# A change to a kernel

A Trainium2 kernel in raw Bass. Each change is traced through the code before it is run; then its result is given, and at the end why.

## The inputs

From the reference program:

~~~python
D_MODEL = 1024
BATCH = 1
SEQ = 256
DEPTH = 1
GRID_W = 64
CTX_LEN = 256
FNET_DIM = 512
FNET_GROUPS = 4
FNET_GROUP_DIM = FNET_DIM // FNET_GROUPS
HG_DIM = 512
HG_HEADS = 4
HG_HEAD_DIM = HG_DIM // HG_HEADS
HG_CHUNK = 16
D_FF = 2816
CONV_K = 3
N_MOD = 6
EPS = 1e-6
OFF_FNET = 0
OFF_Q = OFF_FNET + FNET_DIM
OFF_FF = OFF_Q + HG_DIM
OFF_FB = OFF_FF + HG_DIM
OFF_I = OFF_FB + HG_DIM
OFF_G = OFF_I + HG_DIM
OFF_GA = OFF_G + HG_DIM
OFF_GB = OFF_GA + D_MODEL
IN_DIM = OFF_GB + D_MODEL
N_MEM = 256
MIX_WIDTH = D_MODEL
POOL_WIDTH = MIX_WIDTH // 2
POOL_GROUPS = 4
POOL_GROUP_DIM = POOL_WIDTH // POOL_GROUPS
POOL_WINDOWS = (2, 4, 8, 16)
GLA_VALUE_WIDTH = MIX_WIDTH - POOL_WIDTH
GLA_KEY_WIDTH = GLA_VALUE_WIDTH // 2
GLA_HEADS = 4
GLA_DK = GLA_KEY_WIDTH // GLA_HEADS
GLA_DV = GLA_VALUE_WIDTH // GLA_HEADS
GLA_GATE_RANK = 16
GLA_GATE_NORMALIZER = 16.0
GLA_CHUNK = 64
OFF_Q_2 = POOL_WIDTH
OFF_K = OFF_Q_2 + GLA_KEY_WIDTH
OFF_V = OFF_K + GLA_KEY_WIDTH
def setup_inputs(seed=0):
    out = dict(first_inputs(seed))
    for name, value in second_inputs(seed + 1).items():
        if name != "x":
            out[name + "_2"] = value
    return out
def setup_inputs(seed=0):
    import zlib
    import numpy as np
    out = dict(_drawn_inputs(seed))
    spreads = {}
    factors = {'ctx': 3.802,
     'c_ctx': 3.253,
     'hg_lb': 8.0,
     'hg_onorm_g': 3.762,
     'ffn_conv_b': 7.614,
     'gk_b_2': 3.334,
     'gla_norm_w_2': 2.92,
     'norm_xattn_w_2': 8.0,
     'norm_mem_w_2': 6.968,
     'ffn_conv_b_2': 45.449,
     'norm_ffn_w_2': 8.0}
    for name, (base, spread) in spreads.items():
        noise = np.random.default_rng([zlib.crc32(name.encode()), seed]).standard_normal(out[name].shape)
        drawn = base * np.exp(spread * noise) if base else spread * noise
        out[name] = jnp.asarray(drawn.astype(out[name].dtype))
    for name, factor in factors.items():
        out[name] = (out[name] * factor).astype(out[name].dtype)
    return out
~~~

## The kernel

This version passes the check below. Parts that the changes do not touch are left out, as marked.

~~~python
import numpy as np
import concourse.bass as bass
from concourse import mybir
from contextlib import ExitStack
F32 = mybir.dt.float32
F32R = mybir.dt.float32r
U8 = mybir.dt.uint8
ALU = mybir.AluOpType
ACT = mybir.ActivationFunctionType
AX = mybir.AxisListType.X
KT = 8
L = 256
NFF = 22
RAW = 4
# ... lines 15 to 21 stand in the diff
VOFF = {}
_at = 0
for _n, _w in VEC:
    VOFF[_n] = _at
# ... lines 26 to 33 left out
class Queues:
    def __init__(self):
        self.ops = {e: [] for e in ("sync", "pe", "act", "dve", "pool")}
        self.count = {}
        self.marks = []
    def op(self, engine, fn, *after, signal=True):
        waits = {}
        def add(t):
            if t is None:
                return
            if isinstance(t, list):
                for x in t:
                    add(x)
            else:
                waits[t[0]] = max(waits.get(t[0], 0), t[1])
# ... lines 49 to 54 left out
        self.ops[engine].append((waits, fn, (engine, 1) if signal else None))
        return token
    def mark(self, name):
        self.marks.append((name, len(self.ops["pe"])))
    def dma(self, engine, sem, out, src, *after):
        self.count[sem] = self.count.get(sem, 0) + 16
        self.op(engine, lambda e: e.dma_start(out, src), *after, signal=False)
        waits, fn, _ = self.ops[engine][-1]
        self.ops[engine][-1] = (waits, fn, (sem, 16))
        return (sem, self.count[sem])
    def run(self, engine, eng, sems):
        seen = {}
        for waits, fn, inc in self.ops[engine]:
            for s, v in sorted(waits.items()):
                if seen.get(s, 0) < v:
                    eng.wait_ge(sems[s], v)
# ... lines 71 to 76 left out
        self.bufs, self.n, self.last = bufs, 0, [[] for _ in bufs]
    def take(self):
        i = self.n % len(self.bufs)
        self.n += 1
        last = self.last[i]
        assert last is not None, "a buffer is taken before it is given back"
        self.last[i] = None
        return i, self.bufs[i], last
    def give(self, i, *tokens):
        self.last[i] = list(tokens)
# ... lines 87 to 93 left out
    def load_more(self, upto=None):
        while self.plan is not None and self.loaded < (len(self.plan) if upto is None else upto):
            j = self.loaded
            if j >= RAW and j - RAW not in self.raw_free:
                return
            name, n, k0, k1, _ = self.plan[j]
            self.tok_load[j] = self.q.dma(
                "sync", f"w{j % RAW}", self.raw[:, j % RAW, 0:(k1 - k0) * 128],
                self.dram[name][n, :, k0 * 128:k1 * 128], self.raw_free.get(j - RAW))
            self.loaded += 1
# ... lines 104 to 127 left out
    def use(self, name, n, k0=0, k1=None, where="pool"):
        k1 = WEIGHTS[name][0] if k1 is None else k1
        i = len(self.used)
        self.used.append((name, n, k0, k1, where))
        if self.plan is None:
            z = self.hi[:, 0, :].rearrange("p (k n) -> p k n", k=8)
            return i, z, z, [], []
        assert self.plan[i] == self.used[i]
        self.load_more()
        self.split_more()
        s = self.hl_index[i] % HL
        hi = self.hi[:, s, :].rearrange("p (k n) -> p k n", k=8)
        lo = self.lo[:, s, :].rearrange("p (k n) -> p k n", k=8)
        return i, hi, lo, [self.tok_split[i][0]], [self.tok_split[i][1]]
# ... lines 142 to 145 left out
def emit(q, W, D, M, banks):
    op = q.op
    lin_ring = Ring(banks[0:4])
    aux_ring = Ring(banks[4:8])
    sq_ring = Ring([M["sq"][:, i, :] for i in range(2)])
    ht_ring = Ring([M["ht"][:, i, :] for i in range(2)])
    rs_ring = Ring([M["rstd"][:, :]])
    vec, ident, ones, cst = M["vec"], M["ident"], M["ones"], M["cst"]
    xT = M["xT"]
    def col(name, i=0, n=1):
        return vec[:, VOFF[name] + i:VOFF[name] + i + n]
    def pe(fn, *after, signal=False):
        return op("pe", fn, *after, signal=signal)
    def mm(out, lhsT, rhs, start, stop, *after, signal=False, share=False):
        return op("pe", lambda e: e.matmul(out, lhsT, rhs, start=start, stop=stop, skip_group_check=share),
                  *after, signal=signal)
    def act(out, in_, func, *after, **kw):
        return op("act", lambda e: e.activation(out, in_, func, **kw), *after)
    def tt(out, a, b, alu, *after, eng="dve"):
        return op(eng, lambda e: e.tensor_tensor(out, a, b, alu), *after)
    def ts(out, a, s1, s2, o1, o2, *after, eng="dve"):
        if o2 is None:
            return op(eng, lambda e: e.tensor_scalar(out, a, s1, None, o1), *after)
        return op(eng, lambda e: e.tensor_scalar(out, a, s1, s2, o1, o2), *after)
    def stt(out, a, s, b, o1, o2, *after):
        return op("dve", lambda e: e.scalar_tensor_tensor(out=out, in0=a, scalar=s, in1=b, op0=o1, op1=o2),
                  *after)
    def copy(out, a, *after, eng="dve"):
        return op(eng, lambda e: e.tensor_copy(out, a), *after)
    def memset(ap, v, *after, eng="dve"):
        return op(eng, lambda e: e.memset(ap, v), *after)
    def halves(hi, lo, src, *after, eng="dve", src2=None):
        a = act(hi, src, ACT.Copy, *after)
        b = tt(lo, src if src2 is None else src2, hi.bitcast(F32), ALU.subtract, a, *after, eng=eng)
        return [a, b]
    def lin(name, n, ps, xh, xl, x_tok, bank_free, k0=0, k1=None, first=True, last=True, where="pool"):
        k1 = WEIGHTS[name][0] if k1 is None else k1
        i, wh, wl, t_hi, t_lo = W.use(name, n, k0, k1, where)
        for k in range(k0, k1):
            a, z = first and k == k0, last and k == k1 - 1
            mm(ps, wh[:, k - k0, :], xh(k), a, False, t_hi, x_tok(k)[:1], bank_free if a else None)
            mm(ps, wl[:, k - k0, :], xh(k), False, False, t_lo)
# ... lines 188 to 196 stand in the diff
                ps = banks_[m // 2][:, (m % 2) * 256:(m % 2) * 256 + 256]
                for k4 in range(4):
                    k = 4 * half + k4
                    first, last = k == 0, k == KT - 1
                    mm(ps, xh(k, m), wh[:, k4, :], first and m % 2 == 0, False, t_hi, x_tok(k),
                       frees[m // 2] if first else None, share=True)
                    mm(ps, xh(k, m), wl[:, k4, :], False, False, t_lo, share=True)
                    t = mm(ps, xl(k, m), wh[:, k4, :], False, last, signal=m == count - 1 and k4 == 3, share=True)
            W.done(i, t)
        return t
    class Stats:
        def __init__(self, count, n):
            self.b, self.ps, self.free = aux_ring.take()
            self.count, self.n, self.i = count, n, 0
        def add(self, src, *after):
            s, sq, free = sq_ring.take()
            t = act(sq[:, 0:self.n], src, ACT.Square, free, *after)
            self.i += 1
            last = self.i == self.count
            m = mm(self.ps[:, 0:self.n], ones[:, :], sq[:, 0:self.n], self.i == 1, last, t, t_ones,
                   self.free if self.i == 1 else None, signal=True)
            sq_ring.give(s, m)
            self.t = m
            return t
        def add2(self, src, src2, after, after2):
            s, sq, free = sq_ring.take()
            act(sq[:, 0:L], src, ACT.Square, free, after)
            t = act(sq[:, L:2 * L], src2, ACT.Square, after2)
            self.i += 1
# ... lines 226 to 233 stand in the diff
            r, rs, free = rs_ring.take()
            t = act(rs[:, 0:self.n], self.ps[:, 0:self.n], ACT.Sqrt, self.t, t_cst, free,
                    scale=scale, bias=cst[:, eps_col:eps_col + 1])
            aux_ring.give(self.b, t)
            t = op("dve", lambda e: e.reciprocal(rs[:, 0:self.n], rs[:, 0:self.n]), t)
            return r, rs[:, 0:self.n], t
    def rcol_at(rs, t_rs, out):
        b, ps, free = aux_ring.take()
        for m in range(2):
            t = pe(lambda e, m=m: e.transpose(ps[:, m * 128:m * 128 + 128], rs[:, m * 128:m * 128 + 128], ident[:, :]),
                   t_rs, t_id, free, signal=True)
        t_misc["rcol"] = copy(out, ps[:, 0:256:128], t)
        aux_ring.give(b, t_misc["rcol"])
    t_misc = {}
    t_cb = []
    mod, amul = M["mod"], M["amul"]
    cb, cbx, junk, ada_buf = M["cb"], M["cbx"], M["junk"], M["ada_buf"]
    slot_free = {}
    def ada_load(engine, j, slot):
        t_misc["load", j] = (slot, q.dma(engine, f"a{slot}", ada_buf[:, slot, :], D["adaT"][j, :, :],
                                         slot_free.get(slot)))
    def ada_sum(j, who, out, c_rows, *after):
        slot, t = t_misc["load", j]
        t = op("dve", lambda e: e.tensor_tensor_reduce(out, ada_buf[:, slot, :], c_rows, 1.0, 0.0, ALU.mult,
# ... lines 258 to 285 stand in the diff
        if j >= end:
            return
        ada_at[0] += 1
        slot = t_misc["load", j][0]
        t = ada_sum(j, 0, ada_buf[:, slot, :], cb[:, :])
        if j + 2 < end:
            ada_load("sync", j + 2, slot)
        t_misc["ada"] = t
        if j % 8 == 7:
            t_misc["mod", j // 8] = tt(mod[:, j - 7:j + 1, 0], mod[:, j - 7:j + 1, 0], col("ada_b", j - 7, 8),
# ... lines 296 to 314 stand in the diff
    t_cst = memset(cst[:, 1:2], 1.0)
    def lb(h):
# ... lines 317 to 386 stand in the diff
    a0, a1 = col("hg_lb", 0, 4), col("hg_lb", 4, 4)
    t = tt(lbs[:, 0:4], a0, a1, ALU.max, t_vec)
    t0 = tt(lbs[:, 4:8], a0, lbs[:, 0:4], ALU.subtract, t)
    t1 = tt(lbs[:, 8:12], a1, lbs[:, 0:4], ALU.subtract, t)
    t = act(lbs[:, 4:12], lbs[:, 4:12], ACT.Exp, t0, t1)
    t2 = tt(lbs[:, 0:4], lbs[:, 4:8], lbs[:, 8:12], ALU.add, t, t1)
# ... lines 393 to 401 stand in the diff
        return hcl[:, k, 0:L]
    def ht_(k):
        return hc_tok[k]
    q.mark("w_in")
    f, kk, V = M["f"], M["kk"], M["V"]
    t_f = {}
    for j in range(8):
        d, h = j // 4, j % 4
        b, ps, free = lin_ring.take()
        t = lin("w_in", IN_FF + j, ps[:, :], lambda k: hch[:, k, :], lambda k: hcl[:, k, :], ht_, free)
        s, sg, fs = sq_ring.take()
# ... lines 413 to 419 stand in the diff
        ada_step()
    t_k = t_f[1, 3]
    for n in range(2):
        (ba, pa, fa), (bb, pb, fb) = lin_ring.take(), lin_ring.take()
        t = lin_tok("w_in_t", 2 + n, [pa, pb], lambda k, m: hch[:, k, m * 128:m * 128 + 128],
                    lambda k, m: hcl[:, k, m * 128:m * 128 + 128], ht_, [fa, fb])
        for i, (b, ps) in enumerate(((ba, pa), (bb, pb))):
            t_V = act(V[:, 2 * i:2 * i + 2, n * 256:n * 256 + 256], ps[:, :].rearrange("p (m n) -> p m n", m=2),
                      ACT.Copy, t)
            lin_ring.give(b, t_V)
# ... lines 430 to 436 stand in the diff
        op("dve", lambda e, h=h: e.tensor_tensor_scan(
            suf[:, 0, h, 254::-1], f[:, 1, 0, h, 255:0:-1], one255, 1.0, ALU.mult, ALU.mult), t_f[0, h], t_one)
        t_suf = op("dve", lambda e, h=h: e.tensor_tensor_scan(
            suf[:, 1, h, 1:256], f[:, 1, 1, h, 0:255], one255, 1.0, ALU.mult, ALU.mult), t_f[1, h], t_one)
    t_kc = [tt(kk[:, 1, d, :, :], kk[:, 1, d, :, :], suf[:, d, :, :], ALU.mult, t_suf, t_k) for d in range(2)]
    q.mark("q")
    qx, Q2 = M["qx"], M["Q2"]
    for h in range(4):
        b, ps, free = lin_ring.take()
# ... lines 446 to 455 left out
    q.mark("ctxS")
    t_kcT = []
    for d in range(2):
        for s_ in range(2):
            b, ps, free = aux_ring.take()
            for h in range(4):
# ... lines 462 to 468 stand in the diff
    for d in range(2):
        b, ps, free = aux_ring.take()
        for h in range(4):
            for s_ in range(2):
                t = mm(ps[:, h * 128:h * 128 + 128], kcT[:, d, s_, h, :], V[:, 2 + s_, h * 128:h * 128 + 128],
                       s_ == 0, s_ == 1, t_kcT, t_V, free, signal=True)
# ... lines 475 to 477 left out
    gab, Gs, FN, t_gab = M["gab"], M["Gs"], M["FN"], {}
    def fill_gate(j):
        b, ps, free = lin_ring.take()
        t = lin("w_in", IN_GA + j, ps[:, 0:L], hx, hxl, ht_, free)
        t_gab[j] = act(gab[:, j, :], ps[:, 0:L], ACT.Sigmoid, t, t_S0_pe, t_misc["diag"])
        lin_ring.give(b, t_gab[j])
# ... lines 484 to 497 stand in the diff
            + [lambda j=j: fill_gate(j) for j in range(16)])
    def fillers(n):
        for _ in range(n):
            if fill:
                fill.pop(0)()
    A, Tt, mask = M["A"], M["T"], M["mask"]
# ... lines 504 to 518 left out
        b, ps, free = aux_ring.take()
# ... lines 520 to 534 left out
    t_upd, t_tot = [t_Q, t_ks], t_k
    for level in range(7):
        s = 1 << level
        for st_ in range(2):
            b, ps, free = aux_ring.take()
            for h in range(4):
# ... lines 541 to 544 left out
                t_sc = mm(block_cols(out, s, 0), kx[:, 1, h, tile], block_cols(Q2[:, 0, h, tile], s, 0),
                          True, True, signal=h == 3)
# ... lines 547 to 555 left out
        for buf, odd, tx, to in ((Q2[:, 1], 1, T[0], 0), (Q2[:, 0], 0, T[1], 1),
                                 (kx[:, 0], 0, T[0], 1), (kx[:, 1], 1, T[1], 0)):
# ... lines 558 to 562 left out
        t_upd, t_tot = u, tn
    T = tots(7)
    t_A2 = []
    for st_ in range(2):
        b, ps, free = aux_ring.take()
# ... lines 568 to 571 left out
        t_A2.append(copy(A[:, st_, :, (1 - st_) * 128:(1 - st_) * 128 + 128],
                         ps[:, :].rearrange("p (h n) -> p h n", h=4), t, t_kc))
        aux_ring.give(b, t_A2[-1])
    t_Qf = [tt(Q2[:, 1, :, 128:256], Q2[:, 1, :, 128:256], T[0][:, :, 0:1].broadcast_to((128, 4, 128)),
               ALU.mult, t, t_tot, t_upd),
            tt(Q2[:, 0, :, 0:128], Q2[:, 0, :, 0:128], T[1][:, :, 1:2].broadcast_to((128, 4, 128)),
# ... lines 578 to 589 stand in the diff
                t = stt(ht[:, 0:L], ps[:, j * L:j * L + L], gain(h), rs[:, j * L:j * L + L],
                        ALU.mult, ALU.mult, t_rs, free)
                t2 = tt(ht[:, 0:L], ht[:, 0:L], gate(h), ALU.mult, t, gate_tok(h))
# ... lines 593 to 599 stand in the diff
        b, ps, free = aux_ring.take()
        for j in range(2):
            h = 2 * n + j
            o = ps[:, j * L:j * L + L]
            hs = slice(h * 128, h * 128 + 128)
            mm(o, V[:, 0, hs], A[:, 0, h, :], True, False, t_A2, t_pick, free)
            mm(o, V[:, 1, hs], A[:, 1, h, :], False, False)
            mm(o, S0[:, 0, h, :], Q2[:, 1, h, :], False, False, t_Qf, t_S0)
# ... lines 608 to 613 stand in the diff
    dft, PP, fmh, fml = M["dft"], M["PP"], M["fmh"], M["fml"]
    fm_tok = []
    for g in range(4):
        b, ps, free = lin_ring.take()
        for m in range(2):
            t = mm(ps[:, :], FN[:, m, g * 128:g * 128 + 128], dft[:, m * 512:m * 512 + 512], m == 0, m == 1,
                   t_misc["fn", g], t_dft, free, signal=m == 1)
        t = act(PP[:, g, :], ps[:, :], ACT.Copy, t, t_hc_free)
        lin_ring.give(b, t)
        b, ps, free = lin_ring.take()
        mm(ps[:, 0:L], dft[:, 1024:1152], PP[:, g, 0:L], True, False, t, free)
        t = mm(ps[:, 0:L], dft[:, 1152:1280], PP[:, g, L:2 * L], False, True, signal=True)
# ... lines 626 to 631 stand in the diff
    over = [t_o, t_Qf, t_pick, t_A2]
    t_cb[:] = [act(cb[:, :], cb[:, :], ACT.Silu,
                   q.dma("sync", "l_cb2", cb[:, :], D["c_row"].broadcast_to((128, 1024)), over))]
    for slot in (4, 5):
        slot_free[slot] = over
        ada_load("sync", 36 + slot, slot)
    for j in range(8):
        ada_step(48)
        b, ps, free = lin_ring.take()
# ... lines 641 to 648 stand in the diff
        h, ht, free = ht_ring.take()
        t = tt(ht[:, 0:L], ps[:, 0:L], gab[:, 8 + j, :], ALU.mult, t, free, t_gab[8 + j])
        lin_ring.give(b, t)
# ... lines 652 to 658 stand in the diff
            b, ps, free = lin_ring.take()
            for n, (k0, k1) in enumerate(chunks):
                t = lin(name, j, ps[:, 0:L], xh, xl, x_tok, free, k0, k1, n == 0, n == len(chunks) - 1)
            if gate is None:
                t = tt(xT[:, j, :], ps[:, 0:L], xT[:, j, :], ALU.add, t, x_tok_old)
            else:
# ... lines 665 to 681 stand in the diff
        ri, rs, t_rs = st.rsqrt(1.0 / 1024, 0)
        out = []
        for k in range(KT):
            h, ht, free = ht_ring.take()
            t = stt(ht[:, 0:L], xT[:, k, :], gain(k), rs, ALU.mult, ALU.mult, t_rs, toks[k], free, extra)
            if shift is not None:
                t = ts(ht[:, 0:L], ht[:, 0:L], shift(k), None, ALU.add, None, t)
            out.append(halves(dst_hi[:, k, :], dst_lo[:, k, :], ht[:, 0:L], t, dst_free))
            ht_ring.give(h, *out[-1])
        rs_ring.give(ri, t)
        return out, t
    t_pe_now = ("pe", q.count["pe"])
# ... lines 694 to 699 stand in the diff
        g_tok = []
        chain, shut = {}, []
# ... lines 702 to 715 left out
        for i in range(NFF):
            ins = []
            for half in range(2):
# ... lines 719 to 724 left out
                t = act(acc, ps[:, 0:L], ACT.Identity, t, a_free, free0, scale=conv.weight(n, conv.centre),
                        bias=conv.bias(n))
# ... lines 727 to 733 left out
            for tap in conv.others:
                for half, (n, p, z, t, a, acc) in enumerate(ins):
                    dst, src = conv.shifted(acc, z, tap)
# ... lines 737 to 773 left out
    st, x_toks = ffn("up", "down", h2h, h2l, h2_tok, conv, pads, accs, sgs, M["gh"], M["gl"],
                     [t_pe_now, x_toks], lambda j: mod[:, 40 + j, 0:1], t_misc["mod", 5], t_xread)
    q.mark("x2norm")
    ri, rs, t_rs = st.rsqrt(1.0 / 1024, 0)
    st = Stats(KT, L)
    toks = []
# ... lines 780 to 795 left out
    B = M
# ... lines 797 to 806 left out
    gl_, zb, az, lg, cs2 = B["glow"], B["zb"], B["az"], B["lg"], B["cs2"]
    b, ps, free = lin_ring.take()
# ... lines 809 to 811 left out
    b, ps, free = lin_ring.take()
# ... lines 813 to 834 left out
        b, ps, free = lin_ring.take()
# ... lines 836 to 839 left out
        b, ps, free = lin_ring.take()
# ... lines 841 to 850 left out
    pp, V2, rg = B["pp"], B["V2"], B["rg"]
    for g in range(4):
        b, ps, free = lin_ring.take()
# ... lines 854 to 867 left out
        b, ps, free = lin_ring.take()
# ... lines 869 to 878 left out
    def pairs(key, ksl, query, qsl, *after):
        out = []
        for p in range(2):
            b, ps, free = aux_ring.take()
            for i in range(2):
                r = slice(64 * p, 64 * p + 64)
                t = mm(ps[:, i * 128:i * 128 + 128], key[r, i, ksl], query[r, i, qsl], True, True, after, free,
                       signal=i == 1)
# ... lines 887 to 900 left out
    for p, (b, ps, t) in enumerate(pairs(k128, slice(0, 128), q128, slice(0, 128), t_128)):
# ... lines 902 to 904 left out
        b, ps, free = lin_ring.take()
# ... lines 906 to 910 left out
    o_banks = []
    for n in range(2):
        b, ps, free = aux_ring.take()
        for j in range(2):
            h = 2 * n + j
            o = ps[:, j * L:j * L + L]
            hs = slice(h * 128, h * 128 + 128)
# ... lines 918 to 923 stand in the diff
        b, ps, free = lin_ring.take()
        t = mm(ps[:, 0:L], B["poolw"][:, g * 128:g * 128 + 128], pl[:, g, :], True, True, t_pl, t_pw, free,
               signal=True)
        h, ht, free = ht_ring.take()
        t = ts(ht[:, 0:L], ps[:, 0:L], col("pool_scale_2", g), None, ALU.mult, None, t, free)
# ... lines 929 to 936 stand in the diff
    q.mark("xattn")
    t_pe_now = ("pe", q.count["pe"])
    hm_tok, t_xread = norm_halves(st, lambda k: col("norm_xattn_w_2", k), x_toks, hmh, hml, t_pe_now)
    qT, E, PT, oh, ol, sm = B["qT"], B["E"], B["PT"], B["oh"], B["ol"], B["sm"]
# ... lines 941 to 945 left out
    def scores(h):
        b, ps, free = aux_ring.take()
        for s_ in range(2):
# ... lines 949 to 955 left out
        ei, ee, free = e_ring.take()
        for s_ in range(2):
            t_ex = act(ee[:, s_ * L:s_ * L + L], ps[:, s_ * L:s_ * L + L], ACT.Exp, t, free, free4,
                       scale=1.0 / 16, bias=nm[:, s_:s_ + 1], accum_out=su[:, s_:s_ + 1])
        aux_ring.give(b, t_ex)
        t = op("dve", lambda e: e.reciprocal(rc, su), t_ex)
        for s_ in range(2):
            t_pr = ts(ee[:, s_ * L:s_ * L + L], ee[:, s_ * L:s_ * L + L], rc[:, s_:s_ + 1], None, ALU.mult, None, t)
        soft[h] = (ei, ee, t_pr)
    def mix(h):
        ei, ee, t = soft.pop(h)
        b, ps, free = aux_ring.take()
        for m in range(2):
            for s_ in range(2):
                tp = pe(lambda e, o=ps[:, m * L + s_ * 128:m * L + s_ * 128 + 128],
                        i=ee[:, s_ * L + m * 128:s_ * L + m * 128 + 128]: e.transpose(o, i, ident[:, :]),
                        t, free, signal=True)
        e_ring.give(ei, tp)
        pi, pt, free = pt_ring.take()
        t = act(pt, ps[:, :], ACT.Copy, tp, free, free4)
        aux_ring.give(b, t)
        b, ps, free = lin_ring.take()
# ... lines 978 to 984 stand in the diff
        o_tok.extend([pair, pair])
        lin_ring.give(b, *pair)
    t_qT = []
    for h in range(4):
        for i in range(2):
            b, ps, free = lin_ring.take()
# ... lines 991 to 1000 stand in the diff
    q.mark("ffn2n")
    t_pe_now = ("pe", q.count["pe"])
    hf_tok, t_xread = norm_halves(st, lambda k: col("norm_ffn_w_2", k), x_toks, hmh, hml, t_pe_now)
    conv = Conv1()
    st, x_toks = ffn("up2", "down2", hmh, hml, hf_tok, conv, pads, accs, sgs, M["gh"], M["gl"],
                     [t_pe_now, x_toks], None, None, t_xread)
    q.mark("final")
    ri, rs, t_rs = st.rsqrt(1.0 / 1024, 0)
# ... lines 1009 to 1013 left out
def program(nc, D):
    with ExitStack() as ctx:
        def at(name, kb, shape, dt=F32):
            return nc.alloc_sbuf_tensor_at(name, shape, dt, offset=MEM0 + int(kb * 1024))
        M = {}
        def put(name, kb, shape, dt=F32):
            M[name] = at(name, kb, shape, dt)
        put("vec", 0, [128, NVEC])
        put("ident", 3.5, [128, 128])
        put("ones", 4, [128, 128])
# ... lines 1024 to 1030 stand in the diff
        put("sm", 11.75, [128, 32])
        put("xT", 12, [128, 8, L])
        put("kT", 20, [128, 8, L])
        put("vM", 28, [128, 2, 1024])
        put("raw", 36, [128, RAW, 1024])
        put("whi", 52, [128, HL, 1024], F32R)
        put("wlo", 68, [128, HL, 1024], F32R)
        put("sq", 84, [128, 2, 512])
        put("ht", 88, [128, 2, 512])
# ... lines 1040 to 1052 stand in the diff
        put("kk", Z + 48, [128, 2, 2, 4, L])
        put("T", Z + 56, [128, 2048])
        put("mh", Z + 48, [128, 8, L], F32R)
        put("ml", Z + 56, [128, 8, L], F32R)
        put("Q2", Z + 64, [128, 2, 4, L])
# ... lines 1058 to 1065 stand in the diff
        put("cb", Z + 72, [128, 1024])
        put("Gs", Z + 100, [128, 4, L])
        put("FN", Z + 104, [128, 2, 512])
# ... lines 1069 to 1109 left out
        banks = [ctx.enter_context(nc.psum_tensor(f"bank{i}", [128, 512], F32)) for i in range(8)]
# ... lines 1111 to 1115 left out
        _, first = compose(None)
        q, _ = compose(first.used)
        names = sorted({s for ops in q.ops.values() for _, _, inc in ops if inc for s in [inc[0]]})
        sems = {s: ctx.enter_context(nc.semaphore(f"s_{s}")) for s in names}
        block = ctx.enter_context(nc.Block())
        @block.sync
        def _(eng):
            q.run("sync", eng, sems)
        @block.tensor
        def _(eng):
            q.run("pe", eng, sems)
        @block.scalar
        def _(eng):
            q.run("act", eng, sems)
        @block.vector
        def _(eng):
            q.run("dve", eng, sems)
        @block.gpsimd
        def _(eng):
            q.run("pool", eng, sems)
def constants():
# ... lines 1137 to 1141 left out
    scale = 1.0 / np.sqrt(L * 128.0)
# ... lines 1143 to 1151 left out
    mask = np.concatenate(masks, axis=1).astype(np.float32)
# ... lines 1153 to 1155 left out
def kernel(**inputs):
# ... lines 1157 to 1176 left out
    w_in2 = np.concatenate([w2[:, 0:1536], w2[:, 1552:2064], w2[:, 1536:1552],
                            np.zeros((1024, 112), np.float32)], axis=1)
    arrays = {
        "vec": np.ascontiguousarray(np.concatenate([columns(n, w) for n, w in VEC], axis=1)),
        "xT": tokens(x["x"]), "ctxT": tokens(x["ctx"]), "memT": tokens(x["mem_2"]),
# ... lines 1182 to 1187 stand in the diff
        "w_in2_t": blocks_t(w2[:, 1024:1536]), "w_in": blocks(x["w_in"][0]),
        "w_a": blocks(x["w_a"][0]), "w_b": blocks(x["w_b"][0]), "w_out": blocks(x["w_out"][0]),
        "up": blocks(x["ffn_up"][0]), "down": blocks(x["ffn_down"][0]), "w_in2": blocks(w_in2),
# ... lines 1191 to 1195 left out
    D = {n: nc.dram_tensor(f"in_{n}", a.shape, mybir.dt.from_np(a.dtype), kind="ExternalInput").ap()
         for n, a in arrays.items()}
    D["out"] = nc.dram_tensor("out_y", (128, 8, L), F32, kind="ExternalOutput").ap()
# ... lines 1199 to 1202 left out
~~~

## The check

Each version is built for the chip and then run in the instruction-level simulator with its race detector on. The run must end, and the outputs must be finite and agree with the reference within bounds. A version can fail by a data race, a semaphore race, a deadlock, NaN or inf, wrong values, a read of memory that it has not written, or a refusal by the build. The simulator fills memory that was never written with NaN and refuses most reads of bytes that still belong to an earlier tile.

## Change 1, to the kernel above

~~~diff
--- before.py
+++ after.py
@@ -15,7 +15,7 @@
 HL = 4
 MEM0 = 16512
 EPS = 1e-6
-VEC = [("ada_b", 48), ("norm1_g", 8), ("norm2_g", 8), ("final_g", 8),
+VEC = [("c", 8), ("c_ctx", 8), ("ada_b", 48), ("norm1_g", 8), ("norm2_g", 8), ("final_g", 8),
        ("norm_mix_w_2", 8), ("norm_xattn_w_2", 8), ("norm_mem_w_2", 8), ("norm_ffn_w_2", 8),
        ("norm_final_w_2", 8), ("hg_onorm_g", 4), ("gla_norm_w_2", 1), ("hg_lb", 8), ("pool_scale_2", 4),
        ("gk_b_2", 2), ("ffn_conv_b", 44), ("ffn_conv_b_2", 44), ("ffn_conv_w", 396), ("ffn_conv_w_2", 132)]
@@ -188,9 +188,9 @@
             t = mm(ps, wh[:, k - k0, :], xl(k), False, z, x_tok(k), signal=k == k1 - 1)
         W.done(i, t)
         return t
-    def lin_tok(name, n, banks_, xh, xl, x_tok, frees):
+    def lin_tok(name, n, banks_, xh, xl, x_tok, frees, where="pool"):
         for half in range(2):
-            i, wh, wl, t_hi, t_lo = W.use(name, 2 * n + half)
+            i, wh, wl, t_hi, t_lo = W.use(name, 2 * n + half, where=where if half else "pool")
             wh, wl = (w.rearrange("p k n -> p (k n)").rearrange("p (k n) -> p k n", n=256) for w in (wh, wl))
             count = 2 * len(banks_)
             for m in range(count):
@@ -226,8 +226,8 @@
             self.t = mm(self.ps[:, :], ones[:, :], sq[:, :], self.i == 1, self.i == self.count, t, t_ones,
                         self.free if self.i == 1 else None, signal=True)
             sq_ring.give(s, self.t)
-        def rsqrt_to(self, out, scale, eps_col):
-            t = act(out, self.ps[:, 0:self.n], ACT.Sqrt, self.t, t_cst, scale=scale, bias=cst[:, eps_col:eps_col + 1])
+        def rsqrt_to(self, out, scale, eps_col, *free):
+            t = act(out, self.ps[:, 0:self.n], ACT.Sqrt, self.t, t_cst, free, scale=scale, bias=cst[:, eps_col:eps_col + 1])
             aux_ring.give(self.b, t)
             return op("dve", lambda e: e.reciprocal(out, out), t)
         def rsqrt(self, scale, eps_col):
@@ -258,28 +258,11 @@
                                                        ALU.add, mod[:, j, who:who + 1]), t, t_cb, after)
         slot_free[slot] = t
         return t
-    FIRST = [k + 8 * part for k in range(KT) for part in range(2)]
-    first_at = [0, 0]
-    def first_load(engine):
-        i = first_at[0]
-        if i < 16:
-            ada_load(engine, FIRST[i], i % 6)
-            first_at[0] += 1
-    def first_step():
-        i = first_at[1]
-        if i == 16:
-            return
-        first_at[1] += 1
-        j = FIRST[i]
+    def shift_step(j):
         t_misc["junk"] = ada_sum(j, 1, junk[:, :], cbx[:, :], t_misc.get("junk"))
-        t = ada_sum(j, 0, ada_buf[:, i % 6, :], cb[:, :], t_misc["junk"])
-        first_load("sync")
-        if i % 2:
-            k = i // 2
-            t = tt(mod[:, k:k + 9:8, :], mod[:, k:k + 9:8, :],
-                   vec[:, VOFF["ada_b"] + k:VOFF["ada_b"] + k + 9:8].unsqueeze(2).broadcast_to((128, 2, 2)),
-                   ALU.add, t)
-            t_misc["amul", k] = ts(amul[:, k, :], mod[:, k + 8, :], 1.0, col("norm1_g", k), ALU.add, ALU.mult, t)
+        t_misc["shift"] = ada_sum(j, 0, ada_buf[:, j % 6, :], cb[:, :], t_misc["junk"])
+        if j < 2:
+            ada_load("sync", j + 6, j)
     ada_at = [16]
     def ada_step(end=40):
         j = ada_at[0]
@@ -296,19 +279,21 @@
                                        ALU.add, t)
     t_cb0 = q.dma("act", "l_cb", M["cb"][:, :], D["c_row"].broadcast_to((128, 1024)))
     t_cbx0 = q.dma("act", "l_cbx", M["cbx"][:, :], D["cc_row"].broadcast_to((128, 1024)))
-    t_mem = [q.dma("act", f"l_mem{i}", M["memT"][:, 4 * i:4 * i + 4, :], D["memT"][:, 4 * i:4 * i + 4, :])
-             for i in range(2)]
     t_vec = q.dma("sync", "l_vec", vec[:, :], D["vec"])
-    first_load("sync")
-    first_load("sync")
-    W.load_more(2)
-    first_load("sync")
-    first_load("sync")
-    W.load_more()
-    first_load("sync")
-    first_load("sync")
-    t_x = q.dma("sync", "l_x", xT[:, :, :], D["xT"])
-    t_ctx = q.dma("sync", "l_ctx", M["ctxT"][:, :, :], D["ctxT"])
+    ada_sc, cs, arow = M["ada_sc"], M["cs"], M["arow"]
+    t_x, t_ctx, t_sc = [], [], []
+    def scale_load():
+        k = len(t_sc)
+        t_sc.append(q.dma("sync", f"l_sc{k}", ada_sc[:, k, :], D["ada"][k, :, :]))
+    for j in range(6):
+        ada_load("sync", j, j)
+        if j:
+            scale_load()
+        if 1 < j < 4:
+            i = j - 2
+            s = slice(4 * i, 4 * i + 4)
+            t_x.append(q.dma("sync", f"l_x{i}", xT[:, s, :], D["xT"][:, s, :]))
+            t_ctx.append(q.dma("sync", f"l_ctx{i}", M["ctxT"][:, s, :], D["ctxT"][:, s, :]))
     t_id = q.dma("sync", "l_id", ident[:, :], D["ident"])
     t_ones = memset(ones[:, :], 1.0)
     memset(cst[:, 0:1], EPS)
@@ -317,70 +302,77 @@
         return lbs[:, 12 + h:13 + h]
     def omlb(h):
         return lbs[:, 16 + h:17 + h]
+    act(cs[:, :, 0], col("c", 0, 8), ACT.Silu, t_vec)
+    t_cs = act(cs[:, :, 1], col("c_ctx", 0, 8), ACT.Silu, t_vec)
     t_cb.extend([act(v[:, :], v[:, :], ACT.Silu, t) for v, t in ((cb, t_cb0), (cbx, t_cbx0))])
-    q.mark("mem")
-    memT, mnh, mnl = M["memT"], M["mnh"], M["mnl"]
-    st = Stats(KT, L)
-    mn_tok = []
+    q.mark("mod")
+    hch, hcl, ctxT = M["hch"], M["hcl"], M["ctxT"]
+    rows = [lin_ring.take() for _ in range(2)]
+    st_x = Stats(KT, 2 * L)
     for k in range(KT):
-        st.add(memT[:, k, :], t_mem[k // 4])
-        h, ht, free = ht_ring.take()
-        t = act(ht[:, 0:L], memT[:, k, :], ACT.Copy, t_mem[k // 4], t_vec, free, scale=col("norm_mem_w_2", k))
-        mn_tok.append(halves(mnh[:, k, :], mnl[:, k, :], ht[:, 0:L], t, eng="pool"))
-        ht_ring.give(h, *mn_tok[-1])
-    t_mem_read = t
-    rs_mem = M["rs_mem"]
-    first_step()
-    first_step()
-    t_rs_mem = st.rsqrt_to(rs_mem[:, :], 1.0 / 1024, 0)
-    for _ in range(4):
-        first_step()
-    kT, vM = M["kT"], M["vM"]
-    hch, hcl, ctxT = M["hch"], M["hcl"], M["ctxT"]
-    t_kv = []
+        if k == 6:
+            W.load_more()
+        shift_step(k)
+        if k in (2, 3, 4):
+            scale_load()
+        for h in range(2):
+            b, ps, free = rows[h]
+            t_ada = mm(ps[0:2, :], cs[:, k, :], ada_sc[:, k, h * 512:h * 512 + 512], k == 0, k == KT - 1,
+                       t_sc[k], t_cs, free, signal=True)
+        st_x.add2(xT[:, k, :], ctxT[:, k, :], t_x[k // 4], t_ctx[k // 4])
+    for n, (b, ps, free) in enumerate(rows):
+        t_row = act(arow[:, n * 512:n * 512 + 512], ps[0:2, :], ACT.Copy, t_ada)
+        lin_ring.give(b, t_row)
+    ri, rs, t_rs = st_x.rsqrt(1.0 / 1024, 0)
+    b, ps, free = aux_ring.take()
+    for j in range(8):
+        t = pe(lambda e, j=j, ps=ps: e.transpose(ps[:, 2 * j:2 * j + 2], arow[:, j * 128:j * 128 + 128], ident[0:2, 0:2]),
+               t_row, t_id, free, signal=True)
+    t = tt(mod[:, 8:16, :], ps[:, 0:16].rearrange("p (j w) -> p j w", w=2),
+           col("ada_b", 8, 8).unsqueeze(2).broadcast_to((128, 8, 2)), ALU.add, t, t_vec)
+    aux_ring.give(b, t)
+    t_amul = stt(amul[:, :, :], mod[:, 8:16, :], 1.0, col("norm1_g", 0, 8).unsqueeze(2).broadcast_to((128, 8, 2)),
+                 ALU.add, ALU.mult, t)
+    t_shift = tt(mod[:, 0:8, :], mod[:, 0:8, :], col("ada_b", 0, 8).unsqueeze(2).broadcast_to((128, 8, 2)),
+                 ALU.add, t_misc["shift"], t_vec)
     hc_tok = []
-    def hc_step(k):
+    for k in range(KT):
         h, ht, free = ht_ring.take()
         toks = []
         for w, src in enumerate((xT, ctxT)):
             c = slice(w * L, w * L + L)
-            t = stt(ht[:, c], src[:, k, :], amul[:, k, w:w + 1], rs[:, c], ALU.mult, ALU.mult, t_rs,
-                    t_misc["amul", k], free)
-            t = act(ht[:, c], ht[:, c], ACT.Identity, t, bias=mod[:, k, w:w + 1])
-            toks.append(t)
+            t = stt(ht[:, c], src[:, k, :], amul[:, k, w:w + 1], rs[:, c], ALU.mult, ALU.mult, t_rs, t_amul, free)
+            toks.append(act(ht[:, c], ht[:, c], ACT.Identity, t, t_shift, bias=mod[:, k, w:w + 1]))
         hc_tok.append(halves(hch[:, k, :], hcl[:, k, :], ht, toks, eng="pool"))
         ht_ring.give(h, *hc_tok[-1])
-    st_x = Stats(KT, 2 * L)
-    rcol = M["rcol"]
-    for j in range(8):
+    rs_ring.give(ri, t)
+    ada_load("sync", 16, 4)
+    ada_load("sync", 17, 5)
+    memT, mnh, mnl, kT, vM = M["memT"], M["mnh"], M["mnl"], M["kT"], M["vM"]
+    rs_mem, rcol = M["rs_mem"], M["rcol"]
+    mn_tok, t_k0, t_kv = [], [], []
+    def mem_step(k, t_mem, free):
+        if k == 0:
+            t_misc["st"] = Stats(KT, L)
+        t_misc["st"].add(memT[:, k, :], t_mem)
+        h, ht, f_ = ht_ring.take()
+        t = act(ht[:, 0:L], memT[:, k, :], ACT.Copy, t_mem, f_, scale=col("norm_mem_w_2", k))
+        mn_tok.append(halves(mnh[:, k, :], mnl[:, k, :], ht[:, 0:L], t, free))
+        ht_ring.give(h, *mn_tok[-1])
+    def mem_key(j):
         b, ps, free = lin_ring.take()
         t = lin("wk", j, ps[:, 0:L], lambda k: mnh[:, k, :], lambda k: mnl[:, k, :], lambda k: mn_tok[k], free)
-        t_kv.append(act(kT[:, j, :], ps[:, 0:L], ACT.Copy, t))
+        t_k0.append(act(kT[:, j, :], ps[:, 0:L], ACT.Copy, t))
+        lin_ring.give(b, t_k0[-1])
+    def mem_value(n):
+        b, ps, free = lin_ring.take()
+        t = lin_tok("wv", n, [ps], lambda k, m: mnh[:, k, m * 128:m * 128 + 128],
+                    lambda k, m: mnl[:, k, m * 128:m * 128 + 128], lambda k: mn_tok[k], [free])
+        for m in range(2):
+            t_kv.append(act(vM[:, m, n * 256:n * 256 + 256], ps[:, m * 256:m * 256 + 256], ACT.Copy, t, t_misc["rcol"],
+                            scale=rcol[:, m:m + 1]))
         lin_ring.give(b, t_kv[-1])
-        if 1 <= j < 3:
-            for k in range(4 * j - 4, 4 * j):
-                st_x.add2(xT[:, k, :], ctxT[:, k, :], t_x, t_ctx)
-        if j == 0:
-            rcol_at(rs_mem, t_rs_mem, rcol[:, 0:2])
-            t_rcol = t_misc["rcol"]
-        if j == 3:
-            ri, rs, t_rs = st_x.rsqrt(1.0 / 1024, 0)
-        first_step()
-        if j >= 4:
-            hc_step(j - 4)
-    for n in range(4):
-        b, ps, free = lin_ring.take()
-        t_mn_pe = lin_tok("wv", n, [ps], lambda k, m: mnh[:, k, m * 128:m * 128 + 128],
-                          lambda k, m: mnl[:, k, m * 128:m * 128 + 128], lambda k: mn_tok[k], [free])
-        for m in range(2):
-            t = act(vM[:, m, n * 256:n * 256 + 256], ps[:, m * 256:m * 256 + 256], ACT.Copy, t_mn_pe, t_rcol,
-                    scale=rcol[:, m:m + 1])
-        t_kv.append(t)
-        lin_ring.give(b, t)
-        first_step()
-        hc_step(4 + n)
-    rs_ring.give(ri, hc_tok[-1][1])
-    t_msk = q.dma("sync", "l_msk", M["maskf"][:, :], D["mask"], hc_tok[-1], t_misc["junk"])
+    t_msk = q.dma("sync", "l_msk", M["maskf"][:, :], D["mask"], t_ada)
     t_msk = copy(M["mask"][:, :], M["maskf"][:, :], t_msk, eng="pool")
     t_dft = q.dma("sync", "l_dft", M["dft"][:, :], D["dft"])
     lbs = M["lbs"]
@@ -393,9 +385,7 @@
     t2 = op("dve", lambda e: e.reciprocal(lbs[:, 0:4], lbs[:, 0:4]), t2)
     t2 = tt(lbs[:, 12:16], lbs[:, 4:8], lbs[:, 0:4], ALU.mult, t2)
     t_lb = ts(lbs[:, 16:20], lbs[:, 12:16], -1.0, 1.0, ALU.mult, ALU.add, t2)
-    ada_load("sync", 16, 4)
-    ada_load("sync", 17, 5)
-    t_ctx_read = hc_tok[-1]
+    t_ctx_read = [hc_tok[-1], t_misc["shift"]]
     def hx(k):
         return hch[:, k, 0:L]
     def hxl(k):
@@ -413,7 +403,7 @@
         t = act(sg, ps[:, :], ACT.Sigmoid, t, fs)
         lin_ring.give(b, t)
         t = ts(f[:, :, d, h, :], sg.rearrange("p (w t) -> p w t", w=2), omlb(h), lb(h), ALU.mult, ALU.add,
-               t, t_lb, t_mem_read, t_ctx_read, mn_tok[-1])
+               t, t_lb, t_ctx_read)
         sq_ring.give(s, t)
         t_f[d, h] = ts(kk[:, :, d, h, :], f[:, :, d, h, :], -1.0, 1.0, ALU.mult, ALU.add, t)
         ada_step()
@@ -430,7 +420,7 @@
         for _ in range(4):
             ada_step()
     suf, kcT, S0 = M["suf"], M["kcT"], M["S0"]
-    memset(suf[:, 0, :, 255:256], 1.0, t_mn_pe)
+    memset(suf[:, 0, :, 255:256], 1.0, t_ada)
     t_one = memset(suf[:, 1, :, 0:1], 1.0)
     one255 = cst[:, 1:2].broadcast_to((128, 255))
     for h in range(4):
@@ -462,7 +452,7 @@
                 src = kk[:, 1, d, h, s_ * 128:s_ * 128 + 128]
                 t = pe(lambda e, o=ps[:, h * 128:h * 128 + 128], i=src: e.transpose(o, i, ident[:, :]),
                        t_kc, t_id, free, signal=h == 3)
-            t = act(kcT[:, d, s_, :, :], ps[:, :].rearrange("p (h n) -> p h n", h=4), ACT.Copy, t, t_mn_pe)
+            t = act(kcT[:, d, s_, :, :], ps[:, :].rearrange("p (h n) -> p h n", h=4), ACT.Copy, t)
             t_kcT.append(t)
             aux_ring.give(b, t)
     t_S0 = []
@@ -484,14 +474,15 @@
     def fill_g(h):
         b, ps, free = lin_ring.take()
         t = lin("w_in", IN_G + h, ps[:, 0:L], hx, hxl, ht_, free)
-        t = act(Gs[:, h, :], ps[:, 0:L], ACT.Sigmoid, t)
+        t = act(Gs[:, h, :], ps[:, 0:L], ACT.Sigmoid, t, t_msk)
         t_misc["g", h] = tt(Gs[:, h, :], ps[:, 0:L], Gs[:, h, :], ALU.mult, t)
         lin_ring.give(b, t_misc["g", h])
     def fill_fnet(n):
         b, ps, free = lin_ring.take()
         t = lin_tok("w_in_t", n, [ps], lambda k, m: hch[:, k, m * 128:m * 128 + 128],
                     lambda k, m: hcl[:, k, m * 128:m * 128 + 128], ht_, [free])
-        t = act(FN[:, :, n * 256:n * 256 + 256], ps[:, :].rearrange("p (m n) -> p m n", m=2), ACT.Copy, t)
+        t = act(FN[:, :, n * 256:n * 256 + 256], ps[:, :].rearrange("p (m n) -> p m n", m=2), ACT.Copy, t,
+                t_msk)
         t_misc["fn", 2 * n] = t_misc["fn", 2 * n + 1] = t
         lin_ring.give(b, t)
     fill = ([lambda h=h: fill_fnet(h) for h in range(2)] + [lambda h=h: fill_g(h) for h in range(4)]
@@ -578,12 +569,16 @@
                ALU.mult, t, t_tot, t_upd)]
     fillers(1)
     q.mark("readout")
-    def heads_norm(o_banks, gain, gate, gate_tok, dst_hi, dst_lo, dst_free):
-        toks = []
-        for n, (b, ps, t_o) in enumerate(o_banks):
+    def heads_stats(o_banks, bufs, *free):
+        out = []
+        for (b, ps, t_o), rs in zip(o_banks, bufs):
             st = Stats(1, 512)
             st.add(ps[:, :], t_o)
-            ri, rs, t_rs = st.rsqrt(1.0 / 128, 0)
+            out.append((st, rs))
+        return [(rs, st.rsqrt_to(rs, 1.0 / 128, 0, *free)) for st, rs in out]
+    def heads_norm(o_banks, stats, gain, gate, gate_tok, dst_hi, dst_lo, dst_free):
+        toks = []
+        for n, ((b, ps, t_o), (rs, t_rs)) in enumerate(zip(o_banks, stats)):
             for j in range(2):
                 h = 2 * n + j
                 hi_, ht, free = ht_ring.take()
@@ -593,7 +588,6 @@
                 toks.append(halves(dst_hi[:, h, :], dst_lo[:, h, :], ht[:, 0:L], t2, dst_free))
                 ht_ring.give(hi_, *toks[-1])
             aux_ring.give(b, t)
-            rs_ring.give(ri, t)
         return toks
     o_banks = []
     for n in range(2):
@@ -608,6 +602,7 @@
             t = mm(o, S0[:, 1, h, :], Q2[:, 0, h, :], False, True, signal=True)
         o_banks.append((b, ps, t))
     t_o = t
+    stats = heads_stats(o_banks, (M["hr"][:, 0, :], M["hr"][:, 1, :]), t_upd, t_Qf, t_o)
     fillers(99)
     t_hc_free = ("pe", q.count["pe"])
     q.mark("fourier")
@@ -626,6 +621,8 @@
         fm_tok.append(halves(fmh[:, g, :], fml[:, g, :], ps[:, 0:L], t, t_hc_free))
         lin_ring.give(b, *fm_tok[-1])
     ybh, ybl = M["ybh"], M["ybl"]
+    yb_tok = heads_norm(o_banks, stats, lambda h: col("hg_onorm_g", h), lambda h: Gs[:, h, :],
+                        lambda h: t_misc["g", h], ybh, ybl, t_hc_free)
     q.mark("merge")
     mh, ml = M["mh"], M["ml"]
     m_tok = []
@@ -641,8 +638,6 @@
         t = lin("w_a", j, ps[:, 0:L], lambda k: fmh[:, k, :], lambda k: fml[:, k, :], lambda k: fm_tok[k], free)
         t_gab[j] = tt(gab[:, j, :], ps[:, 0:L], gab[:, j, :], ALU.mult, t, t_gab[j])
         lin_ring.give(b, t_gab[j])
-    yb_tok = heads_norm(o_banks, lambda h: col("hg_onorm_g", h), lambda h: Gs[:, h, :],
-                        lambda h: t_misc["g", h], ybh, ybl, t_hc_free)
     for j in range(8):
         b, ps, free = lin_ring.take()
         t = lin("w_b", j, ps[:, 0:L], lambda k: ybh[:, k, :], lambda k: ybl[:, k, :], lambda k: yb_tok[k], free)
@@ -652,7 +647,7 @@
         t = tt(ht[:, 0:L], ht[:, 0:L], gab[:, j, :], ALU.add, t, t_gab[j])
         m_tok.append(halves(mh[:, j, :], ml[:, j, :], ht[:, 0:L], t, t_o, t_upd, t_Qf))
         ht_ring.give(h, *m_tok[-1])
-    def residual(name, xh, xl, x_tok, chunks, gate, gate_tok, x_tok_old):
+    def residual(name, xh, xl, x_tok, chunks, gate, gate_tok, x_tok_old, beside=None):
         st = Stats(KT, L)
         toks, kept = [], None
         for j in range(8):
@@ -665,17 +660,22 @@
                 t = stt(xT[:, j, :], ps[:, 0:L], gate(j), xT[:, j, :], ALU.mult, ALU.add, t, gate_tok, x_tok_old)
             lin_ring.give(b, t)
             toks.append(t)
+            if beside is not None:
+                beside(j)
             if kept is not None:
                 st.add(xT[:, kept, :], toks[kept])
             kept = j
         st.add(xT[:, 7, :], toks[7])
         return st, toks
     q.mark("w_out")
-    t_kv.append(tt(kT[:, :, :], kT[:, :, :], rs_mem[:, :].unsqueeze(1).broadcast_to((128, 8, L)), ALU.mult, t_kv))
+    t_mem = q.dma("sync", "l_mem", memT[:, :, :], D["memT"], t_o, t_upd, t_Qf, t_hc_free)
+    over = [("act", q.count["act"]), ("dve", q.count["dve"]), ("pool", q.count["pool"]), t_hc_free]
     ONE = [(0, 8)]
     DOWN = [(0, 8), (8, 16), (16, 22)]
     st, x_toks = residual("w_out", lambda k: mh[:, k, :], lambda k: ml[:, k, :], lambda k: m_tok[k], ONE,
-                          lambda j: mod[:, 16 + j, 0:1], t_misc["mod", 2], hc_tok[-1])
+                          lambda j: mod[:, 16 + j, 0:1], t_misc["mod", 2], hc_tok[-1],
+                          lambda j: mem_step(j, t_mem, over))
+    t_rs_mem = t_misc["st"].rsqrt_to(rs_mem[:, :], 1.0 / 1024, 0)
     t_amul = stt(amul[:, :, 0], mod[:, 32:40, 0], 1.0, col("norm2_g", 0, 8), ALU.add, ALU.mult,
                  t_misc["mod", 4])
     def norm_halves(st, gain, toks, dst_hi, dst_lo, dst_free, shift=None, extra=None):
@@ -694,6 +694,9 @@
     h2h, h2l = M["h2h"], M["h2l"]
     h2_tok, t_xread = norm_halves(st, lambda k: amul[:, k, 0:1], x_toks, h2h, h2l, t_pe_now,
                                   shift=lambda k: mod[:, 24 + k, 0:1], extra=[t_amul, t_misc["mod", 3]])
+    for j in range(4):
+        mem_key(j)
+    rcol_at(rs_mem, t_rs_mem, rcol[:, 0:2])
     def ffn(up, down, hh, hl, h_tok, conv, pads, accs, sgs, gh, gl, free0, gate, gate_tok, x_old):
         q.mark(up)
         pad_ring, acc_ring, sg_ring = Ring(pads), Ring(accs), Ring(sgs)
@@ -918,6 +921,7 @@
             mm(o, V2[:, 0, hs], A2[:, 0, a2(h), :], True, False, t_A2, t_pick, t_V2, free)
             t = mm(o, V2[:, 1, hs], A2[:, 1, a2(h), :], False, True, signal=True)
         o_banks.append((b, ps, t))
+    stats = heads_stats(o_banks, (B["zb"][:, :], B["az"][:, :]))
     cth, ctl = B["cth"], B["ctl"]
     ct_tok = []
     for g in range(4):
@@ -929,8 +933,12 @@
         lin_ring.give(b, t)
         ct_tok.append(halves(cth[:, g, :], ctl[:, g, :], ht[:, 0:L], t, free3))
         ht_ring.give(h, *ct_tok[-1])
-    ct_tok += heads_norm(o_banks, lambda h: col("gla_norm_w_2"), lambda h: rg[:, h, :],
+    ct_tok += heads_norm(o_banks, stats, lambda h: col("gla_norm_w_2"), lambda h: rg[:, h, :],
                          lambda h: t_misc["r", h], cth[:, 4:8, :], ctl[:, 4:8, :], free3)
+    for j in range(4, 8):
+        mem_key(j)
+    t_kv.append(tt(kT[:, :, :], kT[:, :, :], rs_mem[:, :].unsqueeze(1).broadcast_to((128, 8, L)), ALU.mult, t_k0,
+                   t_rs_mem))
     q.mark("w_out2")
     st, x_toks = residual("w_out2", lambda k: cth[:, k, :], lambda k: ctl[:, k, :], lambda k: ct_tok[k], ONE,
                           None, None, t_xread)
@@ -978,7 +986,7 @@
         for i in range(2):
             for m in range(2):
                 t2 = mm(ps[:, i * L:i * L + L], vM[:, m, (2 * h + i) * 128:(2 * h + i) * 128 + 128],
-                        pt[:, m * L:m * L + L], m == 0, m == 1, t, free, signal=i == 1 and m == 1)
+                        pt[:, m * L:m * L + L], m == 0, m == 1, t, t_kv, free, signal=i == 1 and m == 1)
         pt_ring.give(pi, t2)
         pair = halves(oh[:, 2 * h:2 * h + 2, :].rearrange("p a b -> p (a b)"),
                       ol[:, 2 * h:2 * h + 2, :].rearrange("p a b -> p (a b)"), ps[:, :], t2, free4)
@@ -991,10 +999,10 @@
             t = lin("wq", 2 * h + i, ps[:, 0:L], mh_, ml_, lambda k: hm_tok[k], free)
             t_qT.append(act(qT[:, 2 * h + i, :], ps[:, 0:L], ACT.Copy, t, free4))
             lin_ring.give(b, t_qT[-1])
-        if h >= 2:
-            mix(h - 2)
         scores(h)
-    mix(2)
+        if h:
+            mix(h - 1)
+        mem_value(h)
     mix(3)
     st, x_toks = residual("wo", lambda k: oh[:, k, :], lambda k: ol[:, k, :], lambda k: o_tok[k], ONE,
                           None, None, t_xread)
@@ -1024,7 +1032,8 @@
         put("mask", 4.5, [128, 1280], U8)
         put("cst", 5.75, [128, 2])
         put("dft", 6, [128, 1280])
-        put("rcol", 11, [128, 4])
+        put("cs", 11, [128, 8, 2])
+        put("rcol", 11.0625, [128, 4])
         put("mod", 11.125, [128, 48, 2])
         put("amul", 11.5, [128, 8, 2])
         put("lbs", 11.625, [128, 20])
@@ -1040,13 +1049,16 @@
         put("rstd", 92, [128, 512])
         Z = 94
         put("maskf", Z + 100, [128, 1280])
-        put("rs_mem", Z + 112, [128, L])
+        put("rs_mem", 10, [128, L])
         put("ada_buf", Z + 48, [128, 6, 1024])
-        put("junk", Z + 100, [128, 1024])
-        put("cbx", Z + 104, [128, 1024])
+        put("ada_sc", Z + 76, [128, 8, 1024])
+        put("junk", Z + 32, [128, 1024])
+        put("cbx", Z + 36, [128, 1024])
+        put("arow", Z + 108, [2, 1024])
+        put("hr", Z + 32, [128, 2, 512])
         put("hch", Z, [128, 8, 512], F32R)
         put("hcl", Z + 16, [128, 8, 512], F32R)
-        put("memT", Z + 32, [128, 8, L])
+        put("memT", Z + 36, [128, 8, L])
         put("ctxT", Z + 40, [128, 8, L])
         put("f", Z + 32, [128, 2, 2, 4, L])
         put("A", Z + 40, [128, 2, 4, L])
@@ -1058,8 +1070,8 @@
         put("qx", Z + 72, [128, 4, L])
         put("V", Z + 76, [128, 4, 512])
         put("gab", Z + 84, [128, 16, L])
-        put("mnh", Z + 84, [128, 8, L], F32R)
-        put("mnl", Z + 92, [128, 8, L], F32R)
+        put("mnh", Z + 97.5, [128, 8, L], F32R)
+        put("mnl", Z + 105.5, [128, 8, L], F32R)
         put("kcT", Z + 84, [128, 2, 2, 4, 128])
         put("suf", Z + 92, [128, 2, 4, L])
         put("ksum", Z + 92, [128, 4, L])
@@ -1182,6 +1194,7 @@
         "pool_w": np.ascontiguousarray(x["pool_w_2"][0].transpose(1, 0, 2).reshape(128, 512)),
         "gk_w2": np.ascontiguousarray(x["gk_w2_2"][0]),
         "wk": blocks(x["xattn_wkv_2"][0][:, 0:1024]), "wv": blocks_t(x["xattn_wkv_2"][0][:, 1024:2048]),
+        "ada": np.ascontiguousarray(x["ada_w"][0][:, 1024:2048].reshape(8, 128, 1024)),
         "c_row": np.ascontiguousarray(x["c"]), "cc_row": np.ascontiguousarray(x["c_ctx"].reshape(1, 1024)),
         "adaT": np.ascontiguousarray(x["ada_w"][0].T.reshape(48, 128, 1024)),
         "w_in_t": blocks_t(np.concatenate([x["w_in"][0][:, 0:512], x["w_in"][0][:, 2048:2560]], axis=1)),
~~~

### Trace

1. The diff in order.
- `VEC` gains `c` and `c_ctx`, 16 columns. `lin_tok` gains `where`. `rsqrt_to` gains `*free`.
- `first_load`/`first_step` become `shift_step`. The scale part of the modulation moves to PE: `cs`, `ada_sc`, `arow`, two lin banks and one aux bank.
- Loads: `t_x` and `t_ctx` become lists, and eight `l_sc{k}` DMAs appear.
- The memory norm, keys and values leave the start. They become `mem_step` (in w_out), `mem_key` (4 before the FFN, 4 before w_out2) and `mem_value` (in xattn).
- `maskf` waits for `t_ada`; `f`, `suf`, `kcT`, `Gs` and `FN` get changed waits.
- `heads_stats` is split from `heads_norm`, and the first `heads_norm` moves before w_a.
- `mix` waits `t_kv`. Map: `cs`, `rcol`, `rs_mem`, `ada_sc`, `junk`, `cbx`, `arow`, `hr`, `memT`, `mnh` and `mnl` are placed. DRAM gains `ada`.

2. Small columns. The old `VEC` sums to 747; the new sum is 763, or 3052 bytes, below `ident` at 3584. `cs` takes 64 bytes at 11, reaching 11.0625. `rcol` takes 16 bytes there, below `mod` at 11.125. `dft` is 5120 bytes, 6 to 11, and does not touch `cs`.

3. Top of SBUF. `mnl` ends at Z+113.5 = 207.5 KiB = 212480 bytes. Adding 16512 gives 228992, below 229376. It fits by 384 bytes; the descriptor scratch is under `MEM0`. `arow` ends at Z+112.

4. Opening loads. j=0: adaT 0. j=1: adaT 1, sc0. j=2: adaT 2, sc1, x0, ctx0. j=3: adaT 3, sc2, x1, ctx1. j=4: sc3; j=5: sc4. Loop trips k=2,3,4 issue sc5, sc6, sc7, so `t_sc[5]` exists before k=5 uses it. `shift_step(0)` loads 6 into slot 0 and `shift_step(1)` loads 7 into slot 1, each behind `slot_free`; j=6 reads `j % 6` = 0. The slots agree.

5. Can the new order deadlock? Every token passed to `op` names an operation already emitted, and each engine runs in emission order. The waits therefore form no cycle, `t_mem` and the reordered weight uses included.

6. Scale product. `cs[:, k, :]` is [128,2] and `ada_sc[:, k, h*512:...]` is [128,512], so the output `ps[0:2, :]` is one bank. The two halves use separate lin banks, each with start at k=0 and stop at k=7. `arow` is [2,1024], copied by ScalarE after `t_ada`, the last matmul. Transposes give [128,2] at columns 2j with `ident[0:2, 0:2]`, behind `t_row` and `t_id`. The `(j w)` view and `ada_b` columns 8 to 15 match mod rows 8 to 15. The host slice `[:, 1024:2048].reshape(8,128,1024)` has the same row chunks as `c`, if `columns` lays out `c` like the other vectors; that function is left out. Then (mod+1)*norm1_g is formed behind `t`. The VectorE add has one PSUM input, so it is legal.

7. Same-engine reads. The Trainium skill's Vector page says DRAIN does not make a read-after-write safe. `t_shift` waits `t_misc["shift"]`, the last sum; lower tokens on that semaphore are covered. `t_amul` waits `t`, and `act(... Identity, t, t_shift` waits for the shift. Those reads are held.

8. Who frees Z+32 to Z+48 for `f`? It covers `junk`, `cbx` and `ctxT`. The sums end at `t_misc["shift"]`. The ctxT squares precede the ScalarE token in `hc_tok[-1]`, and the ctxT stt reads lie behind it. `t_ctx_read` holds both, and `f` waits for it. `kk` over slots 0 to 3 follows on the same engine with the same knowledge.

9. `ada_sc`, Z+76 to Z+108, is read only by PE. `V` and `kcT` wait for a later PE token; `suf` names `t_ada`, and the second memset follows the first on VectorE. `maskf`, Z+100 to Z+105, waits `t_ada`. `Gs` (100 to 104) and `FN` (104 to 108) would overwrite `maskf`; both now carry `t_msk`, which by then is the pool copy's token, not the DMA's. That is the reader's release.

10. Ring counts. Two `o_banks` hold aux banks a and a+1; `heads_stats` takes a+2 and a+3 and gives both back. Any aux take before `heads_norm` would meet the assert. In block one the printed fillers and fourier use `lin_ring`; in block two the loop over g does too. During w_out the residual holds x and `mem_step(0)` takes x+1. `t_misc["st"].rsqrt_to` returns x+1, `norm_halves` returns x, and `rcol_at` takes x+2. `rs_ring.give(ri, t)` names the last stt before any later rsqrt. No assert is reached.

11. `hr`, Z+32 to Z+36, lies over `f`. Its write waits `t_upd, t_Qf, t_o`, which end the scan and its totals in the printed lines. The first `heads_norm` now runs without a PE statistic behind w_a; its `ybh` writes wait `t_hc_free`. Would that touch `PP` or `fmh`? Those places are left out. PP, fmh, fml, ybh and ybl can fit together in the 32 KiB of `hch`/`hcl`, but no printed line proves it.

12. `memT`, Z+36 to Z+44, lies over `f` and `A`; the DMA waits `t_o`, `t_upd`, `t_Qf` and `t_hc_free`. `mnh` at Z+97.5 cuts into `gab[:, 13:16]`, last read by the VectorE multiply and add of the merge. `over` is rebuilt after that loop from the act, dve and pool counts, so those reads are covered, as are `Gs`, `FN` and `arow`. `mnh`/`mnl` must survive to xattn; the FFN and block-two buffers are left out, so their ends cannot be checked.

13. `rs_mem` at 10 to 11 lies over `dft` columns 1024 to 1279. Its ScalarE write waits the memory Stats matmul, later on PE than every fourier matmul. The tensor page says matmuls complete in program order, so the reads are over. `rcol_at` waits `t_rs_mem`, and the kT scaling waits it and all eight `t_k0`.

14. Values. Trip h=0: scores(0), mem_value(0). h=1: scores(1), mix(0), mem_value(1). h=3: mix(2), mem_value(3), then mix(3). Head h reads columns 256h to 256h+255, which `mem_value(h)` writes, and `mix` now names `t_kv`, already holding those tokens. `rcol` is waited in `mem_value`.

15. `heads_stats(o_banks, (B["zb"][:, :], B["az"][:, :]))` has no free token. Its write follows the Stats matmul, which follows `t_o` and so the gate chain. The shapes of `zb` and `az` are left out; the indexing suits [128,512].

16. Weighing. No printed line yields a fault. The riskiest new access is `mnh` over the tail of `gab`, closed at its start by `over`; its long lifetime rests on unseen placements. The forecast is a pass, with a residual chance of an overlap giving a race or wrong values.

Verdict before the run: it passes the check (chance of passing: 77 in 100).

### Result

The version passed the check.

## Why change 1 passed

A near version failed with a data race:

~~~text
RaceCondition: Single-core race (core 0)
WRITE(ada_buf_72) without proper synchronization with prior op WRITE(ada_buf_72) that updates s_a4 to 32, but this WRITE only waited on s_a4 >= 16. Both are SDMA packets (numbered per (queue, engine) ring, over the whole run, in the order their producers registered them): prior is packets on HWDGE queue of SP (qSPDynamicHW) engines 0,1,2,3,4,5,6,7,8,9,10,11,12,13,14,15 (#26 on engine 0); current is packets on HWDGE queue of SP (qSPDynamicHW) engines 0,1,2,3,4,5,6,7,8,9,10,11,12,13,14,15 (#30 on engine 0): same ring (engine 0), but no packet from #26 up to (not including) #30 carries DMB or WB, [cut]
[cut]
~~~

From that version to this one:

~~~diff
--- before.py
+++ after.py
@@ -386,6 +386,4 @@
     t2 = tt(lbs[:, 12:16], lbs[:, 4:8], lbs[:, 0:4], ALU.mult, t2)
     t_lb = ts(lbs[:, 16:20], lbs[:, 12:16], -1.0, 1.0, ALU.mult, ALU.add, t2)
-    ada_load("sync", 16, 4)
-    ada_load("sync", 17, 5)
     t_ctx_read = [hc_tok[-1], t_misc["shift"]]
     def hx(k):
~~~

The easiest place to break was the reuse of `ada_buf` slots 4 and 5. `ada_load` waits only for `slot_free.get(slot)`, and up to the merge, where `slot_free[slot] = over` resets slots 4 and 5, only `ada_sum` renews that entry in the printed code. The code's rule is therefore one sum between two loads of a slot.

In the passing version slot 4 is loaded for j=4 (`s_a4` reaches 16). `shift_step(4)` reads it and sets `slot_free[4]`. Then the single `ada_load("sync", 16, 4)` after `rs_ring.give(ri, t)` raises the semaphore to 32. `ada_step` sums 16 before it calls `ada_load("sync", j + 2, slot)`, so load 18 waits for a reader that itself waited for 32. Slot 5 runs the same way with 5, 17 and 19.

The near version also kept the old pair after `t_lb`. Its second load of 16 still found the token of the sum for j=4, so it knew only `s_a4 >= 16` while the first copy was in flight. That is the message's pair: the prior write "updates s_a4 to 32", this one "only waited on s_a4 >= 16". The message adds that no barrier packet orders the shared ring. The Trainium skill's DMA page states the same rule: the same engine or queue does not order a DMA after an earlier DMA's write, and the issuer must wait for the first one's completion semaphore. Deleting the old pair removes the second writer.

The trace in hindsight. The forecast was right, but no step reached the place that the near version shows to be fragile. Step 4 followed slots only through loads 0 to 7, and step 1 leaves out the move of loads 16 and 17, so their single issue after the hc loop was never checked. Recounted, one clause of step 12 is false: the add of the merge reads only `gab[:, j]` for j below 8, so `gab[:, 13:16]` is last read by the VectorE multiply alone. `over` covers that read, so the conclusion stands.

Steps 8, 9, 12, 13 and 14 close real risks with printed lines. Steps 6, 11, 12 and 15 leave the layout of `c`, the placement of `PP` and `fmh`, the lifetime of `mnh`/`mnl` and the shapes of `zb`/`az` to left-out lines. Step 5's claim also covers weight-loading code only partly printed. The pass settles these doubts for the simulator only; a chip was not run.

To carry over. When a prefetch into a reused DMA slot is moved, check that its old call is gone and that a reader renews the slot's free token between any two loads, since one queue does not order two DMA writes.
